# A change to a kernel

A Trainium2 kernel in raw Bass. Each change is traced through the code before it is run; then its result is given, and at the end why.

## The inputs

From the reference program:

~~~python
D_MODEL = 1024
BATCH = 1
SEQ = 128
DEPTH = 2
DEC_BATCH = 1
DEC_SEQ = 512
PAST_LEN = 128
GRID_W = 64
N_EVEN = (DEPTH + 1) // 2
N_ODD = DEPTH // 2
EPS = 1e-6
Q_BLOCK = 128
ROPE_BASE = 10000.0
B_HEADS = 8
B_KV_HEADS = 2
B_HEAD_DIM = 64
A_HEADS = 4
A_QK_DIM = 64
A_V_DIM = 128
A_CHUNK = 64
EVEN_IN = B_HEADS * B_HEAD_DIM + 2 * B_KV_HEADS * B_HEAD_DIM + A_HEADS * (2 * A_QK_DIM + 2 * A_V_DIM) + 4 * A_HEADS
EVEN_MIX = B_HEADS * B_HEAD_DIM + A_HEADS * A_V_DIM
C_HEADS = 8
C_Q_LORA = 384
C_KV_LORA = 256
C_NOPE = 64
C_ROPE = 32
C_V = 64
D_RNN = 512
RG_BLOCKS = 8
RG_BW = D_RNN // RG_BLOCKS
RG_C = 8.0
CONV_W = 4
CONV_LEFT = 2
ODD_IN = C_Q_LORA + C_KV_LORA + C_ROPE + 2 * D_RNN
ODD_MIX = C_HEADS * C_V + D_RNN
N_EXPERTS = 16
EXPERT_FF = 512
EC_CAPACITY = 2
kernel_name = 'hybrid_diffusion_prefix_step'
~~~

The reference program's inputs, by name, type and shape:

~~~text
x_prompt: float32 [1, 128, 1024]
x_sample: float32 [1, 512, 1024]
state_mlstm_C: float32 [1, 1, 2, 4, 64, 128]
state_mlstm_n: float32 [1, 1, 2, 4, 64]
state_mlstm_m: float32 [1, 1, 2, 4]
cache_gqa_k: float32 [1, 1, 128, 2, 64]
cache_gqa_v: float32 [1, 1, 128, 2, 64]
cache_mla_ckv: float32 [1, 1, 128, 256]
cache_mla_krope: float32 [1, 1, 128, 32]
state_rglru_h: float32 [1, 1, 2, 512]
c: float32 [1, 1024]
c_ctx: float32 [1024]
norm1_w: float32 [2, 1024]
norm2_w: float32 [2, 1024]
final_norm_w: float32 [1024]
ada_w: float32 [2, 1024, 6144]
ada_b: float32 [2, 6144]
ev_w_in: float32 [1, 1024, 2320]
ev_w_out: float32 [1, 1024, 1024]
gqa_q_norm: float32 [1, 64]
gqa_k_norm: float32 [1, 64]
mlstm_gate_b: float32 [1, 16]
mlstm_norm_w: float32 [1, 512]
od_w_in: float32 [1, 1024, 1696]
od_w_out: float32 [1, 1024, 1024]
mla_q_norm: float32 [1, 384]
mla_kv_norm: float32 [1, 256]
mla_w_uq: float32 [1, 384, 768]
mla_w_ukv: float32 [1, 256, 1024]
rg_conv_w: float32 [1, 4, 512]
rg_conv_b: float32 [1, 512]
rg_wa: float32 [1, 2, 8, 64, 64]
rg_ba: float32 [1, 2, 512]
rg_wx: float32 [1, 2, 8, 64, 64]
rg_bx: float32 [1, 2, 512]
rg_lambda: float32 [1, 2, 512]
router_w: float32 [2, 1024, 16]
exp_w_gate: float32 [2, 16, 1024, 512]
exp_w_up: float32 [2, 16, 1024, 512]
exp_w_down: float32 [2, 16, 512, 1024]
~~~

## The kernel

This version passes the check below. Parts that the changes do not touch are left out, as marked.

~~~python
import itertools
import math
from contextlib import ExitStack
import concourse.bass as bass
from concourse import mybir
F32 = mybir.dt.float32
F32R = mybir.dt.float32r
U32 = mybir.dt.uint32
I32 = mybir.dt.int32
BF16 = mybir.dt.bfloat16
ALU = mybir.AluOpType
ACT = mybir.ActivationFunctionType
AX = mybir.AxisListType
P = 128
D = 1024
KD = D // P
NS, NP = 512, 128
NT = NS + NP
TILES = NT // P
ST = NS // P
PT = ST
EPS = 1e-6
BH, BKV, BD = 8, 2, 64
# ... lines 24 to 41 left out
class Steps:
    def __init__(self, eng, sem):
        self.eng, self.sem, self.n = eng, sem, 0
    def __call__(self, ins):
        self.n += 1
        ins.then_inc(self.sem, 1)
        return self.n
    def wait(self):
        self.eng.wait_ge(self.sem, self.n)
    def link(self, ins):
        self(ins)
        self.wait()
class Carve:
    def __init__(self, ap, at=0):
        self.ap, self.at = ap, at
    def __call__(self, *dims):
        n = 1
        for d in dims:
            n *= d
        assert self.at + n <= self.ap.shape[1], (self.at, n, self.ap.shape)
        a = self.ap[:, self.at:self.at + n]
        self.at += n
        if len(dims) == 1:
            return a
        names = "abcde"[:len(dims)]
        spec = "p (" + " ".join(names) + ") -> p " + " ".join(names)
        return a.rearrange(spec, **{k: v for k, v in zip(names[1:], dims[1:])})
def build(nc, A, O):
    ctx = ExitStack()
    with ctx:
# ... lines 72 to 79 left out
        def sem(name):
            in_use.append(nc.alloc_semaphore(name))
            return in_use[-1]
# ... lines 83 to 86 left out
        def dram(name, shape):
            return nc.dram_tensor(name, shape, F32, kind="Internal").ap()
# ... lines 89 to 98 left out
        psum = ctx.enter_context(nc.psum_tensor("psum", [P, 8, 512], F32))
# ... lines 100 to 102 left out
        ringf = ring[:, :, :].rearrange("p a b -> p (a b)")
# ... lines 104 to 108 left out
        mc = Carve(small[:, 384:640])
# ... lines 110 to 116 left out
        def piece_source(c, k):
            l, j = CHUNKS[c]
            return A["ada_w"][l, k * P:(k + 1) * P, j * 2048:(j + 1) * 2048]
# ... lines 120 to 124 left out
        def load_bias(sp, c, loaded):
            l, j = CHUNKS[c]
            for g in range(GRP):
                at = j * 2048 + g * 512
                sp.dma_start(modrow[32 * g:32 * g + 2, c % 2, :], A["ada_b"][l:l + 1, at:at + 512].to_broadcast([2, 512])).then_inc(loaded, 16)
        def chunk_rows(dve, own, c, banks):
            for g in range(GRP):
                q = slice(32 * g, 32 * g + 2)
# ... lines 133 to 143 left out
        GR = 52
        def cube(x, at, n):
            return x[:, at:at + KD * n].rearrange("p (k n) -> p k n", k=KD)
        def front_weight(i):
            c, n = FRONT_CUTS[i]
            raw_at = 2 * (i % 2) * 4096
            return cube(ringf, raw_at, n), cube(ring_r, raw_at + 4096, n), cube(ring_r, raw_at, n), A["ev_w_in"][0, :, c:c + n].rearrange("(k p) n -> p k n", p=P)
        R4 = Carve(ringf, 4 * 4096)
# ... lines 152 to 157 left out
        ZEROED = slice(4 * 4096, R4.at)
        nm_r = ring_r[:, R4.at:R4.at + P]
        R4(P)
        one = R4(1)
# ... lines 162 to 167 left out
        XM = Carve(xm[:, :, :].rearrange("p a b -> p (a b)"))
# ... lines 169 to 174 left out
        R2 = Carve(ringf, 2 * 4096)
        qT = R2(4, NT)
# ... lines 177 to 180 left out
        q_pair = xr_r.rearrange("p (h n) -> p h n", h=BH)
# ... lines 182 to 196 left out
        def front():
            s = {n: sem("f0_" + n) for n in ("consts", "cin", "silu", "fixed", "ada", "row_act", "row_dve", "modT", "modcol", "recip", "diag", "tmp", "tmpa", "xhigh",
# ... lines 199 to 202 left out
            s_p = [sem(f"f0_p{i}") for i in range(NMOD)]
            s_ada = [sem(f"f0_ada{k}") for k in range(KD)]
            x_in = [sem(f"f0_x{t}") for t in range(TILES)]
            w_in = [sem(f"f0_w{i}") for i in range(NCUT)]
# ... lines 207 to 219 left out
            def act_done(n):
                return sum(by_act[:n + 1])
            def dve_done(n):
                return sum(by_dve[:n + 1])
# ... lines 224 to 247 left out
            groups = [("kc", PT)] + [(w, t) for t in range(TILES) for w in ("q", "kmq", "mk")]
            def group_copies(g):
                return {"kc": (0, 1), "q": (1, 0), "kmq": (0, 2), "mk": (1, 0)}[groups[g][0]]
            def copied_by(g, who):
                return sum(group_copies(i)[who] for i in range(g + 1))
# ... lines 253 to 256 left out
            def heads(x):
                return x.rearrange("p (h d) -> p h d", d=BD)
            with nc.Block("front") as block:
                @block.sync
                def _(sp):
# ... lines 262 to 264 left out
                    def rope_tables():
                        sp.wait_ge(s["xlow"], TILES)
                        for dst, src in [(tabs, A["rope_b"]), (wqk[:, 0, :], A["gqa_q_norm"].to_broadcast([P, BD])),
                                         (wqk[:, 1, :], A["gqa_k_norm"].to_broadcast([P, BD])), (gtab, A["gate_tab"]), (selpair, A["selpair"]),
                                         (kc, A["cache_gqa_k"][0, 0].rearrange("s h d -> s (h d)"))]:
                            sp.dma_start(dst, src).then_inc(s["tabs"], 16)
                    def late_loads():
                        sp.wait_ge(s["mm"], 4 * TILES)
                        st, sn = A["state_mlstm_C"][0, 0], A["state_mlstm_n"][0, 0]
# ... lines 274 to 278 left out
                        for dst, src in [(vctx, A["cache_gqa_v"][0, 0].rearrange("s h d -> s (h d)")), (masks, A["masks"]), (num_w, A["mlstm_norm_w"].to_broadcast([P, 512]))]:
                            sp.dma_start(dst, src).then_inc(s["late"], 16)
                    sp.dma_start(c_rows[0:KD, :], A["c"].rearrange("a (k p) -> (a k) p", p=P)).then_inc(s["consts"], 16)
                    sp.dma_start(c_rows[KD:2 * KD, :], A["c_ctx"].rearrange("(k p) -> k p", p=P)).then_inc(s["consts"], 16)
                    sp.dma_start(c_rows[2 * KD:3 * KD, :], A["norm1_w"][0].rearrange("(k p) -> k p", p=P)).then_inc(s["consts"], 16)
                    sp.dma_start(c_rows[3 * KD:5 * KD, :], A["ada_b"][0, 0:2 * D].rearrange("(k p) -> k p", p=P)).then_inc(s["consts"], 16)
                    sp.dma_start(ident[:, :], A["ident"]).then_inc(s["consts"], 16)
                    for k in range(KD):
                        sp.dma_start(first_buf[k], piece_source(0, k)).then_inc(s_ada[k], 16)
                    for t in range(TILES):
                        sp.dma_start(xr[:, t, :], A["x_sample"][0, t * P:(t + 1) * P, :] if t < ST else A["x_prompt"][0]).then_inc(x_in[t], 16)
                        if t in (0, 4):
                            sp.dma_start(weights[t // 4][0], weights[t // 4][3]).then_inc(w_in[t // 4], 16)
                    sp.dma_start(gate_b, A["mlstm_gate_b"].to_broadcast([P, 16])).then_inc(s["gb"], 16)
                    sp.wait_ge(s["zero"], 1)
                    with nc.allow_non_contiguous_dma(reason="8 words"):
                        sp.dma_start(S8[0:8, 0:1], A["state_mlstm_m"][0, 0].rearrange("d (h e) -> (d h) e", e=1)).then_inc(s["m0"], 16)
# ... lines 296 to 321 left out
                    sp.dma_start(O[5][0, 0].rearrange("s h d -> s (h d)"), proj[:, PT, C_KB:C_KB + P]).then_inc(s["out"], 16)
                    sp.dma_start(O[6][0, 0].rearrange("s h d -> s (h d)"), proj[:, PT, C_VB:C_VB + P]).then_inc(s["out"], 16)
# ... lines 324 to 328 left out
                def _(pe):
                    def unit(n):
# ... lines 331 to 339 left out
                        tok = slice(t * P, (t + 1) * P)
# ... lines 341 to 357 left out
                    def modcols():
                        pe.wait_ge(s["row_act"], 2)
                        pe.wait_ge(s["row_dve"], 2)
                        for g in range(GRP):
                            q = slice(32 * g, 32 * g + 2)
# ... lines 363 to 441 left out
                def _(act):
                    own = Steps(act, s["aown"])
# ... lines 444 to 483 left out
                    def group(g):
                        what, t = groups[g]
                        b = 4 + g % 2
                        tok = slice(t * P, (t + 1) * P)
                        if what == "q":
                            act.wait_ge(s["group"], g + 1)
                            act.activation(qT[:, :, tok], bank(b).rearrange("p (j c) -> p j c", j=4), ACT.Copy).then_inc(s["g_act"], 1)
# ... lines 491 to 495 left out
                    for what, n in plan:
                        if what == "rows":
                            act.wait_ge(s["ada"], 1)
                            for g in range(2):
                                q = slice(32 * g, 32 * g + 2)
# ... lines 501 to 533 left out
                def _(dve):
                    own = Steps(dve, s["own"])
                    mown = Steps(dve, s["mown"])
                    def apply(t):
# ... lines 538 to 545 left out
                        dve.tensor_tensor(xTl[:, t], xm[:, t % 2, :].rearrange("p (k c) -> p k c", k=KD), xTh[:, :, t * P:(t + 1) * P], ALU.subtract).then_inc(s["xlow"], 1)
# ... lines 547 to 557 left out
                    def weights_low(i):
                        raw, high, low = weights[i][0:3]
                        for k in range(0, KD, 2):
                            dve.wait_ge(s["whigh"], 4 * i + k // 2 + 1)
                            dve.tensor_tensor(low[:, k:k + 2, :], raw[:, k:k + 2, :], high[:, k:k + 2, :], ALU.subtract).then_inc(s["wlow"], 1)
# ... lines 563 to 579 left out
                    def gate(step):
                        both = ((slice(0, 20), P - 1), (slice(32, GR), 0))
                        if step == 1:
                            dve.wait_ge(s["zero"], 1)
                            dve.wait_ge(s["gT"], 1)
                            for q, _ in both:
                                dve.tensor_copy(g_f[q], psum[q, 4, P:2 * P]).then_inc(s["gL"], 1)
                            for q, _ in both:
# ... lines 588 to 592 left out
                            own.link(dve.tensor_tensor(g_f[0:GR], g_m[0:GR], g_b[0:GR], ALU.subtract))
# ... lines 594 to 597 left out
                            own.link(dve.tensor_tensor(g_a[0:GR], g_i[0:GR], g_b[0:GR], ALU.subtract))
# ... lines 599 to 601 left out
                            for q, e in both:
# ... lines 603 to 612 left out
                            dve.sem_inc(s["S"], 1)
                        elif step == 3:
# ... lines 615 to 618 left out
                            for q, e in both:
# ... lines 620 to 625 left out
                            own(dve.tensor_tensor(nm_r[64:64 + GR], g_f[0:GR], nm_r[0:GR], ALU.subtract))
                            dve.wait_ge(s["gE"], 1)
                            for q, e in both:
# ... lines 629 to 636 left out
                    def norm_b(t):
# ... lines 638 to 642 left out
                        own.link(dve.tensor_tensor(heads(qk), heads(qk), r.unsqueeze(2).to_broadcast([P, 10, BD]), ALU.mult))
                        own(dve.tensor_tensor(heads(qk[:, 0:512]), heads(qk[:, 0:512]), wqk[:, 0:1, :].to_broadcast([P, BH, BD]), ALU.mult))
                        own.link(dve.tensor_tensor(heads(qk[:, 512:640]), heads(qk[:, 512:640]), wqk[:, 1:2, :].to_broadcast([P, BKV, BD]), ALU.mult))
                        dve.sem_inc(s["normed"], 1)
                        if t < ST:
                            own.link(dve.tensor_tensor(heads(roped[:, t % 2, :]), heads(qk), tabs[:, t, 0:1, :].to_broadcast([P, 10, BD]), ALU.mult))
# ... lines 649 to 673 left out
                    for what, n in plan:
                        if what == "rows":
                            dve.wait_ge(s["ada"], 1)
                            for g in range(2, GRP):
                                q = slice(32 * g, 32 * g + 2)
# ... lines 679 to 696 left out
                        elif what == "norm_a":
                            dve.wait_ge(s["sq"], n + 1)
                            dve.tensor_reduce(hsum[:, 10 * n:10 * n + 10], heads(roped[:, n % 2, :]), AX.X, ALU.add).then_inc(s["hsum"], 1)
# ... lines 700 to 712 left out
                def _(pool):
                    pool.memset(ringf[:, ZEROED], 0.0).then_inc(s["zero"], 1)
# ... lines 715 to 733 left out
        def mlstm():
            s = {n: sem("ml_" + n) for n in ("kw", "upd", "carry", "qw", "qt", "qc", "ow",
                                             "mask", "E", "st", "W", "inter", "out", "own", "dn", "fwd", "both", "sq", "root",
                                             "last_root", "halves", "ready", "turned", "copied", "h")}
            s2 = Carve(ringf)
# ... lines 739 to 753 left out
            def tile_of(d, i):
                return PT if i == ST else turn_of(d, i)
            def state(d, i):
                return carry[:, d] if i == 0 else CS[:, d, i - 1]
            order = [PT, 0, 1, 2, 3]
            CARRIED = len(steps) - 2
            with nc.Block("mlstm") as block:
                @block.gpsimd
                def _(pool):
                    for n, (d, i) in enumerate(steps):
                        t = turn_of(d, i)
                        if n >= 2:
                            pool.wait_ge(s["qt"], n - 1)
                        pool.tensor_tensor(QW[:, n % 2, :].rearrange("p (h d) -> p h d", d=AQ), proj[:, t, C_QA:C_QA + AH * AQ].rearrange("p (h d) -> p h d", d=AQ),
                                           col(1, d, t, 0, AH).unsqueeze(2).to_broadcast([P, AH, AQ]), ALU.mult).then_inc(s["qw"], 1)
                    for t in range(TILES):
                        pool.tensor_tensor(OA[:, t], OA[:, t], w, ALU.mult).then_inc(s["ow"], 1)
                    halves = Steps(pool, s["halves"])
                    both = (slice(0, 64), slice(64, P))
                    def key_halves(g):
                        own, other = both[g], both[1 - g]
                        halves.link(pool.tensor_copy(k_low[g][own], kT[g][own]))
                        halves(pool.tensor_copy(k_high[g][other], k_low[g][own]))
# ... lines 777 to 790 stand in the diff
                        d, i = sums[u]
                        t = tile_of(d, i)
                        pe.wait_ge(s["kw"], u + 1)
                        if u >= 4:
                            pe.wait_ge(s["carry"], u - 3)
                        for j in range(2):
                            for r in range(2):
                                mm = pe.matmul(psum[r * 64:r * 64 + 64, 4 + u % 4, j * 129:(j + 1) * 129], KW[:, u % 4, 2 * j + r, :],
                                               values_of(t)[:, 2 * j + r, :], start=True, stop=True)
                        mm.then_inc(s["upd"], 1)
                    def turn_query(n):
                        pe.wait_ge(s["qw"], n + 1)
                        if n >= 2:
                            pe.wait_ge(s["qc"], n - 1)
                        for j in range(2):
                            mm = pe.transpose(bank(2 + n % 2)[:, j * P:(j + 1) * P], QW[:, n % 2, j * P:(j + 1) * P], ident[:, :])
                        mm.then_inc(s["qt"], 1)
                    def bounds(i, d):
                        t = order[i]
                        if i:
# ... lines 811 to 818 left out
                    def scores(i):
                        tok = slice(order[i] * P, (order[i] + 1) * P)
# ... lines 821 to 833 left out
                    def from_tile(i, d):
                        t = order[i]
                        pe.wait_ge(s["W"], 2 * i + d + 1)
                        for j in range(2):
                            for r in range(2):
                                mm = pe.matmul(psum[:, 4 + 2 * d + r, j * 129:(j + 1) * 129], E[:, i % 2, d, 2 * r + j, :],
                                               values_of(t)[:, 2 * j + r, :], start=(t == PT and j == 0), stop=(j == 1), skip_group_check=True)
# ... lines 841 to 856 left out
                    for i, t in enumerate(order):
# ... lines 858 to 868 left out
                        if i:
                            pe.wait_ge(s["both"], i)
# ... lines 871 to 875 left out
                def _(act):
# ... lines 877 to 892 left out
                    def squares(i):
                        act.wait_ge(s["both"], i + 1)
# ... lines 895 to 922 left out
                def _(dve):
                    own = Steps(dve, s["own"])
# ... lines 925 to 962 left out
                    def backward(i):
# ... lines 964 to 972 left out
                        ins.then_inc(s["both"], 1)
# ... lines 974 to 979 left out
                    def gated(n):
                        t = order[n]
                        for h in range(AH):
                            sl = slice(h * AV, (h + 1) * AV)
# ... lines 984 to 997 left out
                    own.link(dve.reciprocal(rs[:, 0:4 * last], rs[:, 0:4 * last]))
                    dve.wait_ge(s["ow"], TILES)
                    gated(0)
                    divisors(last, 1)
                    backward(last)
                    for n in range(1, last):
                        gated(n)
                    dve.wait_ge(s["last_root"], 1)
                    own.link(dve.reciprocal(rs[:, 4 * last:4 * TILES], rs[:, 4 * last:4 * TILES]))
                    gated(last)
                @block.sync
                def _(sp):
                    sp.wait_ge(s["carry"], len(sums))
                    for d in range(2):
                        for r in range(2):
                            sp.dma_start(O[2][0, 0, d, r::2].rearrange("j d e -> d j e"), carryp[r * 64:r * 64 + 64, d, :, 0:AV]).then_inc(s["h"], 16)
                            with nc.allow_non_contiguous_dma(reason="words"):
                                sp.dma_start(O[3][0, 0, d, r::2].rearrange("j (d e) -> d j e", e=1), carryp[r * 64:r * 64 + 64, d, :, AV:AV + 1]).then_inc(s["h"], 16)
                    with nc.allow_non_contiguous_dma(reason="words"):
# ... lines 1017 to 1023 stand in the diff
            mx, nb, rsum, rr = (small[:, 300 + 8 * i:300 + 8 * i + NB] for i in range(4))
            units = [(h, t) for h in range(heads) for t in range(TILES)]
            wide = [t < ST for _, t in units]
            N = len(units)
            NSL = len(slots)
            HALF = NT // 2
            ctxT = xm[:, 0, 0:4 * P].rearrange("p (h n) -> p h n", h=4)
            def scores(u):
                b = 2 * (u % 2)
                return psum[:, b:b + 2, 0:HALF] if wide[u] else psum[:, b, short:short + P]
            def rows(u):
                return Pb[:, u % NB, :].rearrange("p (a n) -> p a n", a=2) if wide[u] else Pb[:, u % NB, 0:P]
            def by_act(u):
                return u % TILES == 3
            def wait_rows(eng, u):
                before = (u + TILES - 4) // TILES
                if by_act(u):
                    eng.wait_ge(s["na"], before + 1)
                else:
                    eng.wait_ge(s["n"], u - before + 1)
            with nc.Block(name) as block:
                @block.sync
                def _(sp):
                    if "sync" in extra:
                        extra["sync"](sp, s["p"])
                @block.tensor
                def _(pe):
                    def turn(u):
                        h, t = units[u]
                        wait_rows(pe, u)
                        if u >= 1:
                            pe.wait_ge(s["c0"], u)
# ... lines 1056 to 1080 stand in the diff
                                for n, k in enumerate(parts):
                                    mm = pe.matmul(psum[:, b + a, 0:w.stop - w.start], q_of(h, t), k[:, w], start=(n == 0), stop=(n == len(parts) - 1))
                            mm.then_inc(s["s"], 1)
# ... lines 1084 to 1092 stand in the diff
                        extra["vector"](dve)
                    own = Steps(dve, s["own"])
                    def take(pair):
                        dve.wait_ge(s["o"], pair + 1)
                        dve.tensor_copy(xT[:, pair, 0:NS], psum[:, 6, :]).then_inc(s["out"], 1)
                        dve.tensor_copy(xT[:, pair, NS:NT], psum[:, 7, 0:P]).then_inc(s["out"], 1)
                    for i in range(N + NB - 1):
                        if i < N:
                            dve.wait_ge(s["s"], i + 1)
                            own.link(dve.tensor_reduce(mx[:, i % NB:i % NB + 1], scores(i), AX.XY if wide[i] else AX.X, ALU.max))
                            if i >= NB:
                                dve.wait_ge(s["p"], i - NB + 1)
                            dve.tensor_scalar(nb[:, i % NB:i % NB + 1], mx[:, i % NB:i % NB + 1], -scale, None, ALU.mult).then_inc(s["max"], 1)
                        if 1 <= i <= N:
                            u = i - 1
                            dve.wait_ge(s["p"], u + 1)
                            if u >= NB:
                                wait_rows(dve, u - NB)
                            dve.reciprocal(rr[:, u % NB:u % NB + 1], rsum[:, u % NB:u % NB + 1]).then_inc(s["sum"], 1)
                        if i >= NB - 1:
                            u = i - NB + 1
                            h, t = units[u]
                            dve.wait_ge(s["t"], u + 1)
                            if t == 0 and h >= NSL:
                                dve.wait_ge(s["o"], (h - NSL) // 2 + 1)
                            if wide[u]:
                                dve.tensor_copy(slots[h % NSL][:, :, t * P:(t + 1) * P], psum[:, 4:6, :].rearrange("p a (b c) -> p (a b) c", c=P)[:, 0:TILES, :]).then_inc(s["c0"], 1)
                            else:
# ... lines 1121 to 1127 stand in the diff
                def _(act):
                    if "scalar" in extra:
                        extra["scalar"](act)
                    for i in range(N + NB - 1):
                        if i < N:
                            act.wait_ge(s["max"], i + 1)
                            if i >= NB:
                                act.wait_ge(s["t"], i - NB + 1)
                            act.activation(rows(i), scores(i), ACT.Exp, bias=nb[:, i % NB:i % NB + 1], scale=scale,
                                           accum_out=rsum[:, i % NB:i % NB + 1]).then_inc(s["p"], 1)
                        if 1 <= i <= N and by_act(i - 1):
                            u = i - 1
                            act.wait_ge(s["sum"], u + 1)
                            act.activation(Pb[:, u % NB, :], Pb[:, u % NB, :], ACT.Copy, scale=rr[:, u % NB:u % NB + 1]).then_inc(s["na"], 1)
# ... lines 1142 to 1149 stand in the diff
                        w = NT if wide[u] else P
                        pool.tensor_scalar(Pb[:, u % NB, 0:w], Pb[:, u % NB, 0:w], rr[:, u % NB:u % NB + 1], None, ALU.mult).then_inc(s["n"], 1)
        idx = sb("idx", [CAP, NE], I32)
        gate = sb("gate", [CAP, NE])
        wv = ringf[:, 0:2 * 4096].rearrange("p (k n) -> p k n", k=KD)
        wv_low = ring_r[:, 0:2 * 4096].rearrange("p (k n) -> p k n", k=KD)
        wv_high = ring_r[:, 2 * 4096:4 * 4096].rearrange("p (k n) -> p k n", k=KD)
        def out_loads(l, w_out, s):
            def issue(sp, scored):
                sp.dma_start(wv, w_out.rearrange("(k p) n -> p k n", p=P)).then_inc(s["w"], 16)
                if l == 0:
                    for cond in range(2):
                        sp.dma_start(hold[:, cond, :], mod_rows[l, cond:cond + 1, 2 * D:3 * D].to_broadcast([P, D])).then_inc(s["gm"], 16)
                for t in range(TILES):
                    if l == 0:
                        sp.wait_ge(scored, TILES * (((t + 1) * D - 1) // NT + 1))
                    if l:
                        src = x_rows[t * P:(t + 1) * P, :]
                    else:
                        src = A["x_sample"][0, t * P:(t + 1) * P, :] if t < ST else A["x_prompt"][0]
                    sp.dma_start(xr[:, t, :], src).then_inc(s["x"], 16)
                if l:
                    for cond in range(2):
                        sp.dma_start(hold[:, cond, :], mod_rows[l, cond:cond + 1, 2 * D:3 * D].to_broadcast([P, D])).then_inc(s["gm"], 16)
            return issue
# ... lines 1175 to 1186 left out
        def load_weights(sp, l, m, ready):
            n, e = EXPERT_ORDER[m]
            src = A[EXPERT_W[n]][l, e].rearrange("(p k) n -> p (k n)", p=P)
            sp.dma_start(wraw[m % NSLOT][:, :], src).then_inc(ready[m % NSLOT], 16)
        def expert_semaphores(l):
            return [sem(f"x{l}_w{i}") for i in range(NSLOT)]
        def out_and_route(l, early, ready):
            s = {n: sem(f"o{l}_{n}") for n in ("mods", "mm", "gx", "x", "sq", "root", "own", "xm", "turned", "copied",
                                              "lg", "mx", "ex", "pt", "pown", "recip", "aff", "affT", "top", "it", "st", "row0", "row1",
                                              "whigh", "wlow", "xhigh", "xlow")}
            cs = Carve(projf)
# ... lines 1198 to 1206 left out
            xh = Carve(proj_r, cs.at)(2, KD, P)
# ... lines 1208 to 1210 left out
            trunk = (slice(0, ST), slice(PT, TILES))
            with nc.Block(f"out_{l}") as block:
                @block.sync
                def _(sp):
# ... lines 1215 to 1217 left out
                    sp.dma_start(nw, A["norm2_w"][l:l + 1, :].to_broadcast([P, D])).then_inc(s["mods"], 16)
                    with nc.allow_non_contiguous_dma(reason="64-byte rows"):
                        sp.dma_start(rw, A["router_w"][l].rearrange("(k p) e -> p k e", p=P)).then_inc(s["mods"], 16)
                    for m in range(2):
                        load_weights(sp, l, m, ready)
                    for t in range(TILES):
# ... lines 1224 to 1227 left out
                        if t == PT:
# ... lines 1229 to 1235 left out
                def _(pe):
                    def product(t, h):
# ... lines 1238 to 1242 left out
                        for k in range(KD):
                            if u == 0 and k % 2 == 0:
                                pe.wait_ge(s["wlow"], k // 2 + 1)
                            cut = slice(h * 512, (h + 1) * 512)
# ... lines 1247 to 1279 left out
                    product(PT, 0)
                    turn(ST - 1)
                    logits(ST - 1)
                    product(PT, 1)
                    turn_affinities(0)
                    turn(PT)
                    logits(PT)
# ... lines 1287 to 1291 left out
                def _(dve):
                    own = Steps(dve, s["own"])
# ... lines 1294 to 1310 left out
                    def softmax_start(c):
# ... lines 1312 to 1314 left out
                        dve.tensor_tensor(soft[:, q], v, mxs[:, q].unsqueeze(2).to_broadcast([P, q.stop - q.start, NE]), ALU.subtract).then_inc(s["mx"], 1)
# ... lines 1316 to 1334 left out
                    def rows_low(t):
                        dve.wait_ge(s["xhigh"], t + 1)
                        dve.tensor_tensor(xT_r.rearrange("p (k n) -> p k n", k=KD)[:, :, t * P:(t + 1) * P], xT[:, :, t * P:(t + 1) * P], xh[:, t % 2],
                                          ALU.subtract).then_inc(s["xlow"], 1)
                    rows_low(0)
                    for q in range(4):
                        dve.wait_ge(s["whigh"], q + 1)
                        dve.tensor_tensor(wv_low[:, 2 * q:2 * q + 2, :], wv[:, 2 * q:2 * q + 2, :], wv_high[:, 2 * q:2 * q + 2, :], ALU.subtract).then_inc(s["wlow"], 1)
                    rows_low(1)
                    dve.wait_ge(early["gm"], 32)
                    dve.wait_ge(early["x"], 16 * TILES)
                    for t in range(ST):
                        residual(t, 0)
                        if 1 <= t < PT:
# ... lines 1349 to 1359 left out
                    dve.wait_ge(s["root"], PT + 1)
                    own.link(dve.reciprocal(rstd[:, PT:TILES], rstd[:, PT:TILES]))
                    dve.wait_ge(s["turned"], 2 * (PT - 1))
                    dve.wait_ge(s[f"row{PT % 2}"], 16 * (PT // 2))
                    dve.scalar_tensor_tensor(out=xm[:, PT % 2, :], in0=xr[:, PT, :], scalar=rstd[:, PT:TILES], in1=mods[:, 1, 1, :],
# ... lines 1365 to 1377 left out
                def _(pool):
                    own = Steps(pool, s["pown"])
                    pool.wait_ge(early["gm"], 32)
                    pool.wait_ge(early["x"], 16 * TILES)
                    pool.wait_ge(s["mods"], 16 * 6)
                    for h in range(2):
                        half = slice(h * 512, (h + 1) * 512)
                        pool.wait_ge(s["pt"], h + 1)
                        own.link(pool.tensor_tensor(g2[:, h, :], g2[:, h, :], hold[:, 1, half], ALU.mult))
                        pool.tensor_tensor(xr[:, PT, half], xr[:, PT, half], g2[:, h, :], ALU.add).then_inc(s["x"], 1)
                    pool.wait_ge(s["recip"], 1)
                    pool.tensor_tensor(xm[:, PT % 2, :], xm[:, PT % 2, :], mods[:, 1, 0, :], ALU.add).then_inc(s["xm"], 1)
                @block.scalar
                def _(act):
# ... lines 1392 to 1410 left out
                    act.wait_ge(early["w"], 16)
# ... lines 1412 to 1414 left out
                    for t in range(TILES):
                        if 1 <= t < PT:
# ... lines 1417 to 1419 left out
                        if t < PT:
                            root(t)
                    for h in range(2):
                        act.wait_ge(s["mm"], 2 * PT + h + 1)
                        act.activation(g2[:, h, :], bank((2 * PT + h) % 4), ACT.Copy).then_inc(s["pt"], 1)
                        if h == 0:
                            exponent(0)
                    root(PT)
                    turn_copy(PT)
                    exponent(1)
        y_last, ids, idf = ringf[:, 4096:5120], ringf[:, 5760:6400], ringf[:, 6400:6401]
        pick_last, y_high, y_low = ring_r[:, 5120:5760], ring_r[:, 6408:7432], ring_r[:, 2560:3584]
        def last_result(pe, t, b):
            for h in range(2):
                part = slice(h * 512, (h + 1) * 512)
# ... lines 1435 to 1437 left out
        def experts(l, ready, following, x_in):
            s = {n: sem(f"x{l}_{n}") for n in ("g2", "gat0", "gat1", "xT", "xH", "xL", "hs", "hid", "hT", "hH", "hL",
                                              "ys", "ye", "sc", "high", "low", "half", "mm", "ids", "idf", "lasthigh", "last")}
            M = len(EXPERT_ORDER)
            cs = Carve(projf)
# ... lines 1443 to 1445 left out
            cr = Carve(proj_r, cs.at)
# ... lines 1447 to 1458 left out
            with nc.Block(f"experts_{l}") as block:
                @block.sync
                def _(sp):
# ... lines 1462 to 1473 left out
                    sp.dma_start(ids[0:CAP, :], A["token_ids"].to_broadcast([CAP, NT])).then_inc(s["ids"], 16)
# ... lines 1475 to 1566 left out
                def _(act):
# ... lines 1568 to 1615 left out
                    for c in range(2):
                        part = slice(c * 512, (c + 1) * 512)
# ... lines 1618 to 1620 left out
                def _(dve):
                    def weights_low(m):
                        for h in range(2):
                            dve.wait_ge(s["high"], 2 * m + h + 1)
                            dve.tensor_tensor(low_of(m, h), raw_of(m, h), high_of(m, h), ALU.subtract).then_inc(s["low"], 1)
                    def turn_low(e):
                        for h in range(2):
                            dve.wait_ge(s["xH"], 2 * e + h + 1)
                            dve.tensor_tensor(xgT[:, 1, 4 * h:4 * h + 4, :], bank(h)[:, 0:4 * CAP].rearrange("p (k c) -> p k c", k=4),
                                              xgT[:, 0, 4 * h:4 * h + 4, :], ALU.subtract).then_inc(s["xL"], 1)
                    def hidden_low(e):
                        dve.wait_ge(s["hH"], e + 1)
                        dve.tensor_tensor(hidT[:, 1], bank(6)[:, 0:FB * CAP].rearrange("p (k c) -> p k c", k=FB), hidT[:, 0], ALU.subtract).then_inc(s["hL"], 1)
# ... lines 1634 to 1660 left out
                    for c in range(2):
                        part = slice(c * 512, (c + 1) * 512)
                        dve.scalar_tensor_tensor(out=y_last[0:CAP, part], in0=bank(4 + c)[0:CAP, :], scalar=gate[:, NE - 1:NE], in1=g2[0:CAP, part],
                                                 op0=ALU.mult, op1=ALU.mult).then_inc(s["last"], 1)
                    for c in range(2):
                        part = slice(c * 512, (c + 1) * 512)
                        dve.wait_ge(s["lasthigh"], c + 1)
                        dve.tensor_tensor(y_low[0:CAP, part], y_last[0:CAP, part], y_high[0:CAP, part], ALU.subtract)
        pc = Carve(projf)
# ... lines 1670 to 1680 left out
        wuq = Carve(ringf)(3, CH * CQK)
        xmf = xm[:, :, :].rearrange("p a b -> p (a b)")
        modf = modrow[:, :, :].rearrange("p a b -> p (a b)")
        gate_tiles = [(ringf, 8192 + 1280 * n) for n in range(2)] + [(ringf, 2560 + 1280 * n) for n in range(4)] + [(holdf, 0), (xmf, 0)]
        Rt = [x[:, a:a + NT] for x, a in gate_tiles]
        It = [x[:, a + NT:a + 2 * NT] for x, a in gate_tiles]
        th = [holdf[:, 1280:1280 + NT], xmf[:, 1280:1280 + NT]] + [ringf[:, 20736 + NT * n:20736 + NT * (n + 1)] for n in range(6)]
        nq, nkv, tq = ringf[:, 7680:7680 + CQL], modf[:, NT:NT + CKVL], modf[:, 0:NT]
        ck_rows = ringf[:, 12032:12288]
        qT2 = Carve(projf)(CH, NT)
        SLOT_C = [projf[:, 5120 + 2560 * i:7680 + 2560 * i].rearrange("p (j n) -> p j n", j=TILES) for i in range(2)]
        kT2 = Carve(ringf, 10752)(CH, NT + P)
        v2 = [ringf[:, 8192 + 512 * n:8704 + 512 * n] for n in range(TILES)] + [xmf[:, 512:1024]]
        MLA_TOP = 16896
        Qr = Carve(ringf, MLA_TOP)(TILES, CH * CQK)
        xrc = Carve(xr[:, :, :].rearrange("p a b -> p (a b)"))
        cqT, ckvT = xrc(3, NT), xrc(2, NT + P)
        xtc = Carve(xT[:, 0:4, :].rearrange("p a b -> p (a b)"))
        ra, rb = xtc(ST, CH * CROPE), xtc(ST, CH * CROPE)
        ROWS = [("rg_conv_w", 16), ("rg_conv_b", 4), ("rg_ba", 8), ("rg_bx", 8), ("rg_lambda", 8), ("state_rglru_h", 8)]
        NROW = 5 * KD + sum(c for _, c in ROWS)
# ... lines 1702 to 1706 left out
        def odd_weight(i):
            c, n, raw_at, high_at = ODD_CUTS[i]
            return cube(ringf, raw_at, n), cube(ring_r, high_at, n), cube(ring_r, raw_at, n), A["od_w_in"][0, :, c:c + n].rearrange("(k p) n -> p k n", p=P)
        odd_w = [odd_weight(i) for i in range(len(ODD_CUTS))]
        def odd_ahead():
            s = {n: sem("n1a_" + n) for n in ("rows", "turnrows", "par", "own", "whigh", "w0", "w1", "w2")}
            def sync_first(sp):
                for cond in range(2):
                    sp.dma_start(prow[2 * KD * cond:2 * KD * (cond + 1), :], mod_rows[1, cond, 0:2 * D].rearrange("(k p) -> k p", p=P)).then_inc(s["rows"], 16)
                sp.dma_start(prow[4 * KD:5 * KD, :], A["norm1_w"][1].rearrange("(k p) -> k p", p=P)).then_inc(s["rows"], 16)
                for nm, c in ROWS:
                    a = A[nm]
# ... lines 1719 to 1734 left out
            def vector_before(dve):
                own = Steps(dve, s["own"])
# ... lines 1737 to 1743 left out
                for k in range(0, KD, 2):
                    dve.wait_ge(s["whigh"], k // 2 + 1)
                    dve.tensor_tensor(lo[:, k:k + 2, :], raw[:, k:k + 2, :], high[:, k:k + 2, :], ALU.subtract)
            return {"sync_first": sync_first, "sync_last": sync_last, "tensor_last": tensor_last, "scalar_last": scalar_last,
                    "vector_before": vector_before}
        def odd_front(x_in):
            s = {n: sem("n1_" + n) for n in ("zero", "rg", "tabs", "wxg", "ck", "kvw", "wuq", "whigh", "wlow", "diag", "tmpa", "ab", "sel", "add", "sc", "q",
                                             "ssq", "root", "recip", "turned", "tmp", "xhigh", "xlow", "mm", "act", "dve", "own", "aown",
                                             "conv", "gmm", "sg", "y", "ex", "b", "sqrt", "h", "sum", "gelu", "fin", "cend",
# ... lines 1753 to 1765 left out
            units += [("po0", PT, 0)] + [("po1", t, 0) for t in range(TILES)]
# ... lines 1767 to 1771 left out
            def act_done(n):
                return n + 1 - sum(by_dve[:n + 1])
            def dve_done(n):
                return sum(by_dve[:n + 1])
# ... lines 1776 to 1796 left out
            with nc.Block("odd_front") as block:
                @block.sync
                def _(sp):
                    sp.wait_ge(s["zero"], 1)
                    for d in range(2):
                        for kind, nm in enumerate(("rg_wa", "rg_wx")):
                            for r in range(2):
                                b4 = rgbd.rearrange("p (d w f) n -> p d w f n", d=2, w=2)
                                sp.dma_start(b4[r * 64:r * 64 + 64, d, kind, :, r * 64:r * 64 + 64],
                                             A[nm][0, d].rearrange("(f r) a b -> r a f b", r=2)[r]).then_inc(s["rg"], 16)
                    for dst, src in [(tabs_c, A["rope_c"]), (nq, A["mla_q_norm"].to_broadcast([P, CQL])), (nkv, A["mla_kv_norm"].to_broadcast([P, CKVL])),
                                     (kr_rows, A["cache_mla_krope"][0, 0])]:
# ... lines 1809 to 1811 left out
                    sp.dma_start(ck_rows, A["cache_mla_ckv"][0, 0]).then_inc(s["ck"], 16)
                    sp.wait_ge(s["gmm"], 16)
                    u4 = A["mla_w_ukv"][0].rearrange("(k p) (h u d) -> k u p h d", p=P, u=2, d=CNOPE)
# ... lines 1815 to 1818 left out
                    sp.dma_start(wuq, A["mla_w_uq"][0].rearrange("(k p) n -> p k n", p=P)).then_inc(s["wuq"], 16)
                    sp.wait_ge(s["norm"], TILES)
                    sp.dma_start(O[7][0, 0], po[:, PT, CQL:CQL + CKVL]).then_inc(s["out"], 16)
                    sp.dma_start(O[8][0, 0], po[:, PT, KR0:KR0 + CROPE]).then_inc(s["out"], 16)
# ... lines 1823 to 1953 left out
                def _(act):
                    own = Steps(act, s["aown"])
# ... lines 1956 to 2015 left out
                    for what, n in plan:
# ... lines 2017 to 2075 left out
                        elif what == "qt":
                            if n == 0:
                                act.wait_ge(s["out"], 16 * 2)
                                act.wait_ge(s["sum"], 4)
# ... lines 2080 to 2084 left out
                def _(dve):
                    own = Steps(dve, s["own"])
                    def apply(t):
# ... lines 2088 to 2096 left out
                        dve.tensor_tensor(xTl[:, t], xm[:, t % 2, :].rearrange("p (k c) -> p k c", k=KD), xTh[:, :, t * P:(t + 1) * P], ALU.subtract).then_inc(s["xlow"], 1)
                    def weights_low(i):
                        raw, high, low = odd_w[i][0:3]
                        for k in range(0, KD, 2):
                            if i >= 2:
                                dve.wait_ge(s["whigh"], 4 * (i - 2) + k // 2 + 1)
                            dve.tensor_tensor(low[:, k:k + 2, :], raw[:, k:k + 2, :], high[:, k:k + 2, :], ALU.subtract).then_inc(s["wlow"], 1)
# ... lines 2104 to 2199 left out
                def _(pool):
# ... lines 2201 to 2222 left out
                    for f in range(4):
                        pool.tensor_tensor(xT[:, 4 + f, :], xg[:, f, :], th[2 * f], ALU.mult).then_inc(s["sum"], 1)
        def final_norm(x_in):
            s = {n: sem("f_" + n) for n in ("w", "sel", "add", "sq", "root", "recip", "y", "out")}
            cs = Carve(projf)
# ... lines 2228 to 2230 left out
            with nc.Block("final_norm") as block:
                @block.sync
                def _(sp):
                    sp.dma_start(nw, A["final_norm_w"].rearrange("(a n) -> a n", a=1).to_broadcast([P, D])).then_inc(s["w"], 16)
# ... lines 2235 to 2257 left out
                        dve.tensor_tensor(xr[:, t, :], xr[:, t, :], psum[:, SEL_BANK[t]:SEL_BANK[t] + 2, :].rearrange("p a n -> p (a n)"), ALU.add).then_inc(s["add"], 1)
                    add(0)
                    add(1)
                    for t in range(TILES):
                        dve.wait_ge(s["root"], t + 1)
                        dve.reciprocal(rstd[:, t:t + 1], rstd[:, t:t + 1]).then_inc(s["recip"], 1)
                        if t == 0:
                            dve.wait_ge(s["w"], 16)
                        dve.wait_ge(s["recip"], t + 1)
                        dve.scalar_tensor_tensor(out=xr[:, t, :], in0=xr[:, t, :], scalar=rstd[:, t:t + 1], in1=nw, op0=ALU.mult, op1=ALU.mult).then_inc(s["y"], 1)
                        if t + 2 < TILES:
                            add(t + 2)
        front()
        mlstm()
        clear_semaphores()
        def even_keys(h, t):
            keys = slice(0, NT) if t < ST else slice(NT - P, NT + P)
            return [k[h // 4][:, keys] for k in (k_high, k_low)]
        def even_values(h, t, j):
            g = h // 4
# ... lines 2278 to 2288 stand in the diff
        experts(0, ready, odd_ahead(), x_in)
        odd_front(x_in)
        clear_semaphores()
        early = {n: sem("e1_" + n) for n in ("w", "gm", "x")}
        tmp = Carve(ringf, MLA_TOP)
        slots = SLOT_C + [tmp(TILES, NS), tmp(TILES, NS)]
        attention("mla", CH, CQK ** -0.5, lambda h, t: qT2[0:CQK, h, t * P:(t + 1) * P],
                  lambda h, t: [kT2[0:CQK, h, 0:NT] if t < ST else kT2[0:CQK, h, NT:NT + P]],
                  lambda h, t, j: v2[j if t < ST else TILES][:, h * CV:(h + 1) * CV], slots, tmp, extra={"sync": out_loads(1, A["od_w_out"][0], early)})
        ready = expert_semaphores(1)
        out_and_route(1, early, ready)
        x_in = [sem(f"x2_in{t}") for t in range(TILES)]
        experts(1, ready, None, x_in)
        final_norm(x_in)
def tables():
    import numpy as np
    def rope(half):
        inv = (np.float32(10000.0) ** (-np.arange(half, dtype=np.float32) / np.float32(half))).astype(np.float32)
        t = np.arange(NS)
# ... lines 2308 to 2319 left out
    for d in range(2):
        for t in range(TILES):
            for h in range(AH):
                p = 32 * d + AH * t + h
                step = t if t == PT or d == 0 else ST - 1 - t
# ... lines 2325 to 2333 left out
def kernel(**inputs):
# ... lines 2335 to 2338 left out
    arrays, A = {}, {}
    for name, a in [*inputs.items(), *tables().items()]:
        a = np.ascontiguousarray(a)
        arrays[f"in_{name}_dram"] = a
        A[name] = nc.dram_tensor(f"in_{name}_dram", a.shape, mybir.dt.from_np(a.dtype), kind="ExternalInput").ap()
    O = [nc.dram_tensor(f"out_{i}_dram", shape, F32, kind="ExternalOutput").ap() for i, shape in enumerate(OUTS)]
    build(nc, A, O)
    r = run_bass_kernel_spmd(nc, [arrays], core_ids=[0])
    return tuple(r.results[0][f"out_{i}_dram"] for i in range(len(OUTS)))
~~~

## The check

Each version is built for the chip and then run in the instruction-level simulator with its race detector on. The run must end, and the outputs must be finite and agree with the reference within bounds. A version can fail by a data race, a semaphore race, a deadlock, NaN or inf, wrong values, a read of memory that it has not written, or a refusal by the build. The simulator fills memory that was never written with NaN and refuses most reads of bytes that still belong to an earlier tile.

## Change 1, to the kernel above

~~~diff
--- before.py
+++ after.py
@@ -777,14 +777,10 @@
                         halves.link(pool.tensor_tensor(k_low[g][own], kT[g][own], k_low[g][own], ALU.subtract))
                         halves(pool.tensor_copy(k_high[g][own], kT[g][own]))
                         halves.link(pool.tensor_copy(k_low[g][other], k_low[g][own]))
-                    def query_halves(g):
-                        own, other = both[g], both[1 - g]
-                        four = slice(4 * g, 4 * g + 4)
-                        halves.link(pool.tensor_copy(q_pair[own, four], qT[own]))
-                        halves.link(pool.tensor_tensor(q_pair[other, four], qT[own], q_pair[own, four], ALU.subtract))
-                    for g in range(2):
-                        key_halves(g)
-                        query_halves(g)
+                    key_halves(0)
+                    halves.link(pool.tensor_copy(q_pair[0:64, 0:4], qT[0:64]))
+                    halves.link(pool.tensor_tensor(q_pair[64:P, 0:4], qT[0:64], q_pair[0:64, 0:4], ALU.subtract))
+                    key_halves(1)
                 @block.tensor
                 def _(pe):
                     def add_sum(u):
@@ -1017,7 +1013,7 @@
                         sp.dma_start(O[4][0, 0].rearrange("d (h e) -> (d h) e", e=1), mn8[0:8]).then_inc(s["h"], 16)
                     sp.wait_ge(s["h"], 16 * 9)
         def attention(name, heads, scale, q_of, k_of, v_of, slots, tmp, extra=None, short=0):
-            s = {n: sem(f"{name}_{n}") for n in ("s", "max", "p", "sum", "n", "na", "t", "c0", "o", "out", "own")}
+            s = {n: sem(f"{name}_{n}") for n in ("s", "max", "p", "sum", "n", "na", "t", "c0", "o", "out", "own", "halves")}
             extra = extra or {}
             NB = 4
             Pb = tmp(NB, NT)
@@ -1056,25 +1052,27 @@
                         for j in range(TILES if wide[u] else 1):
                             mm = pe.transpose(psum[:, 4 + j // 4, (j % 4) * P:(j % 4 + 1) * P], Pb[:, u % NB, j * P:(j + 1) * P], ident[:, :])
                         mm.then_inc(s["t"], 1)
-                    def values(pair):
-                        done = TILES * (2 * pair + 2)
-                        pe.wait_ge(s["c0"], done)
-                        if pair >= 1:
-                            pe.wait_ge(s["out"], 2 * pair)
-                        for j in range(TILES):
-                            for r in range(2):
-                                h = 2 * pair + r
-                                pe.matmul(psum[64 * r:64 * r + 64, 6, :], v_of(h, 0, j), slots[h % NSL][:, j, :], start=(j == 0), stop=(j == TILES - 1))
+                    def values(pair, j):
+                        if j == 0:
+                            pe.wait_ge(s["c0"], TILES * (2 * pair + 2))
+                            if pair >= 1:
+                                pe.wait_ge(s["out"], 2 * pair)
                         for r in range(2):
                             h = 2 * pair + r
-                            mm = pe.matmul(psum[64 * r:64 * r + 64, 7, 0:P], v_of(h, PT, 0), ctxT[:, h % 4, :], start=True, stop=True)
-                        mm.then_inc(s["o"], 1)
+                            if j < TILES:
+                                pe.matmul(psum[64 * r:64 * r + 64, 6, :], v_of(h, 0, j), slots[h % NSL][:, j, :], start=(j == 0), stop=(j == TILES - 1))
+                            else:
+                                mm = pe.matmul(psum[64 * r:64 * r + 64, 7, 0:P], v_of(h, PT, 0), ctxT[:, h % 4, :], start=True, stop=True)
+                        if j == TILES:
+                            mm.then_inc(s["o"], 1)
                     for i in range(N + NB - 1):
                         if i < N:
                             h, t = units[i]
                             b = 2 * (i % 2)
                             if i >= 2:
                                 pe.wait_ge(s["p"], i - 1)
+                            if "gpsimd" in extra and t == 0 and h >= 4:
+                                pe.wait_ge(s["halves"], 2 * (h - 3))
                             parts = k_of(h, t)
                             for a in range(2 if wide[i] else 1):
                                 w = slice(a * HALF, (a + 1) * HALF) if wide[i] else slice(0, short + P)
@@ -1084,9 +1082,11 @@
                         if i >= NB - 1:
                             u = i - NB + 1
                             turn(u)
-                            if u % (2 * TILES) == 1 and u > 1:
-                                values(u // (2 * TILES) - 1)
-                    values(heads // 2 - 1)
+                            pair, j = u // (2 * TILES) - 1, u % (2 * TILES) - 1
+                            if pair >= 0 and 0 <= j <= TILES:
+                                values(pair, j)
+                    for j in range(TILES + 1):
+                        values(heads // 2 - 1, j)
                 @block.vector
                 def _(dve):
                     if "vector" in extra:
@@ -1121,7 +1121,7 @@
                                 if h >= 4:
                                     dve.wait_ge(s["o"], (h - 4) // 2 + 1)
                                 dve.tensor_copy(ctxT[:, h % 4, :], psum[:, 4, 0:P]).then_inc(s["c0"], 1)
-                            if u % (2 * TILES) == 4 and u > 4:
+                            if u % (2 * TILES) == 8 and u > 8:
                                 take(u // (2 * TILES) - 1)
                     take(heads // 2 - 1)
                 @block.scalar
@@ -1142,8 +1142,12 @@
                 @block.gpsimd
                 def _(pool):
                     if "gpsimd" in extra:
-                        extra["gpsimd"](pool)
+                        halves = Steps(pool, s["halves"])
                     for u in range(N):
+                        if "gpsimd" in extra and u % TILES == 0 and u // TILES < 4:
+                            if u:
+                                pool.wait_ge(s["n"], u - (u + TILES - 4) // TILES)
+                            extra["gpsimd"](pool, halves, u // TILES)
                         if by_act(u):
                             continue
                         pool.wait_ge(s["sum"], u + 1)
@@ -2278,11 +2282,14 @@
             if t < ST and j == 0:
                 return vctx[:, g * 64:g * 64 + 64]
             return proj[:, (j - 1) if t < ST else PT, C_VB + g * 64:C_VB + g * 64 + 64]
+        def later_queries(pool, halves, j):
+            halves.link(pool.tensor_copy(q_pair[64:P, 4 + j], qT[64:P, j]))
+            halves.link(pool.tensor_tensor(q_pair[0:64, 4 + j], qT[64:P, j], q_pair[64:P, 4 + j], ALU.subtract))
         early = {n: sem("e0_" + n) for n in ("w", "gm", "x")}
         tmp = Carve(ringf, ML_AT)
         slots = [proj[:, :, 0:512], proj[:, :, C_QA:C_QA + 512], tmp(TILES, NS), tmp(TILES, NS)]
         attention("gqa", BH, BD ** -0.5, lambda h, t: q_pair[:, h, t * P:(t + 1) * P],
-                  even_keys, even_values, slots, Carve(ringf, 5 * 4096), extra={"sync": out_loads(0, A["ev_w_out"][0], early)}, short=P)
+                  even_keys, even_values, slots, Carve(ringf, 5 * 4096), extra={"sync": out_loads(0, A["ev_w_out"][0], early), "gpsimd": later_queries}, short=P)
         ready = expert_semaphores(0)
         out_and_route(0, early, ready)
         x_in = [sem(f"x1_in{t}") for t in range(TILES)]
~~~

### Trace

**1. The hunks, in order.**
- mlstm pool: `query_halves` is dissolved. Group 0 of `q_pair` stays between `key_halves(0)` and `key_halves(1)`; group 1 (heads 4 to 7) leaves the block.
- attention: a new semaphore `halves` for each call.
- PE: `values(pair)` becomes `values(pair, j)`, j = 0..5, on PSUM banks 6 and 7; there is a new wait on `halves` before scores at t = 0 for h >= 4.
- PE loop: one piece per unit at u % 10 = 1..6, with the last pair after the loop.
- DVE: `take` moves from u % 10 == 4 to u % 10 == 8.
- pool: `later_queries` runs at u = 0, 5, 10, 15, from u = 5 on behind a wait on `n`.
- gqa call: `later_queries` is defined and passed; it reads `qT[64:P, j]` and writes `q_pair[:, 4 + j]`.

**2. mlstm pool.** For g = 0 the old code had own = 0:64, other = 64:P, four = 0:4. The new literals `q_pair[0:64, 0:4]` and `q_pair[64:P, 0:4]` are the same. `both` is still defined for `key_halves`. The block's last pool instruction is now `halves.link(pool.tensor_copy(k_low[g][other], k_low[g][own]))`, a link, so all pool writes are waited for. The removed links guarded only the removed instructions.

**3. later_queries contents.** For g = 1 the old code copied `qT[64:P]` (4 × 640) to `q_pair[64:P, 4:8]`, then wrote the difference to partitions 0:64. The new code takes one j each time: `q_pair[64:P, 4 + j]` from `qT[64:P, j]`, shape [64, 640], and the difference from the same operands. j = 0..3 covers heads 4..7 exactly. Both inputs start at partition 64, the output at 0, all in SBUF and with no PSUM operand, which GpSimd could not touch. The second instruction reads what the first wrote, and the link between them waits for the increment. That meets the Trainium skill's GPSIMD page, on which consecutive Pool instructions are no barrier between cores.

**4. Pool waits.** At u = 5 the wait is n >= 5 - 6//5 = 4; units 0, 1, 2, 4 have incremented `n` (unit 3 is on ACT), so 4 is reached. At u = 10: 10 - 11//5 = 8. At u = 15: 15 - 16//5 = 12. Each is the pool's own earlier count, so none can block for ever. At u = 0 there is no wait. `halves` reaches 2, 4, 6, 8.

**5. PE waits on halves.** `2 * (h - 3)` gives 2, 4, 6, 8 at units 20, 25, 30, 35. These values are issued before pool units 0, 5, 10, 15, fifteen or more units earlier. Could the pool be stuck behind the PE there? Pool unit 15 needs `sum` 16, hence score 15, which precedes score 35 on the PE. There is no cycle. Only the pool increments `halves`, one at a time with a wait each, so a value has a single meaning.

**6. q_pair against the loads into xr.** `q_pair` is a view of `xr_r`, while `sp.dma_start(xr[:, t, :], src)` writes during attention. Thresholds are 5 × (((t+1)·1024 - 1)//640 + 1): 10, 20, 25, 35, 40, passed `s["p"]`.
- Tile 1 covers columns 1024..2047 (heads 1 to 3), so no late head is touched.
- Tile 2 covers 2048..3071 (heads 3 and 4) and waits for p >= 25, after all head 4 scores.
- Tile 3 covers 3072..4095 (heads 4 to 6) and waits for 35; tile 4 waits for 40.

Each late pool write precedes `halves`, then the score matmul, `s`, `max`, `p`, and the load. The chain closes for heads 4 to 7.

**7. Is qT still intact during attention?** `qT = R2(4, NT)` occupies `ringf` 8192..10751. The sync load `wv` takes 0..8191, which ends just below. `Pb` starts at 5·4096 = 20480. `wv_high` (8192..16383) is used only in `out_0` and `out_1`, later blocks. The remaining tenants are slots 2 and 3, `Carve(ringf, ML_AT)`, 5120 words, written from unit 10 on, while `qT[64:P, 2]` and `[64:P, 3]` are read at units 10 and 15. `ML_AT` is set in left-out lines, so this overlap cannot be settled on the page. No printed line places it inside `qT`.

**8. values, first trip.** u = 11..16 gives pair 0, j = 0..5. At u = 11 it waits c0 >= 10; `turn(11)` already waited c0 >= 11. j = 0..4 issues both r for bank 6 with start at j = 0 and stop at j = 4; j = 5 issues bank 7 and increments `o`. `mm` is assigned at j == TILES before its use. The increment sits on the last matmul, and the tensor-engine page states that matmuls complete in program order, so bank 6 is finished too.

**9. Can the interleaved work disturb open accumulation in bank 6?** Between pieces the PE writes scores to banks 0..3 and transposes to 4 and 5. The skill's PSUM page limits `first_mm` clearing to its own bank and written quadrants. r = 0 and r = 1 use partitions 0:64 and 64:128, which are disjoint quadrants. The partial sums survive.

**10. Slots and ctxT while values is slower.** Pair 0 reads slots 0 and 1 until u = 16. DVE rewrites slot 0 at u = 20 after o >= (4-4)//2 + 1 = 1. At u = 24 `ctxT` index 0 also waits o >= 1. Head 6, u = 30, waits o >= 2, supplied by the PE at u = 26. The producer always comes before the consumer's unit.

**11. take and the reverse order.** `take(0)` at u = 18 waits o >= 1 (PE u = 16); `take(1)` at 28; `take(2)` at 38 waits o >= 3 (PE u = 36). `values(1, 0)` at u = 21 waits out >= 2, supplied at DVE u = 18, which needs only t >= 19 and s >= 22, both before PE u = 21 (i = 24). `values(3, 0)` waits c0 >= 40 and out >= 6; DVE gives these at u = 39 and 38. The final `take(3)` follows. Banks 6 and 7 are never written before the preceding copies finish.

**12. The mla call.** Its `extra` lacks "gpsimd", so the undefined `halves` variable is guarded by `"gpsimd" in extra`, tested first. NSL is 4 there too, so the counts of steps 8 to 11 apply. One extra unused semaphore is small growth; the running total lies in left-out lines.

**13. Weighing.** No race, cycle or altered value was found. The riskiest new access is the late read of `qT` with the late write of `q_pair`. The xr loads are closed by `sp.wait_ge(scored, ...)` and the scores by `pe.wait_ge(s["halves"], 2 * (h - 3))`. The unprinted `ML_AT` is the remaining doubt. The forecast is a pass.

Verdict before the run: it passes the check (chance of passing: 85 in 100).

### Result

The version passed the check. It also gave the right result on a Trainium2 chip.

## Why change 1 passed

A near version failed with a data race:

~~~text
RaceCondition: Serialization hazard (Pool instruction with Q7 core 0 reading SBUF partitions 64-79 then Pool instruction with Q7 core 4 reading SBUF partitions 64-79): the earlier instruction is Pool instruction #55 and engine Pool is only synchronized with Pool instructions through #54 when the current instruction issues; two Q7 cores both reading, or both writing, the same 16 SBUF partitions at the same time can corrupt data and hang the Pool engine (seen on trn2 hardware). Make the Pool engine wait for the earlier instruction's completion before it issues the current one.
Earlier instruction:
[cut]
~~~

From that version to this one:

~~~diff
--- before.py
+++ after.py
@@ -1146,4 +1146,6 @@
                     for u in range(N):
                         if "gpsimd" in extra and u % TILES == 0 and u // TILES < 4:
+                            if u:
+                                pool.wait_ge(s["n"], u - (u + TILES - 4) // TILES)
                             extra["gpsimd"](pool, halves, u // TILES)
                         if by_act(u):
@@ -2283,5 +2285,5 @@
         def later_queries(pool, halves, j):
             halves.link(pool.tensor_copy(q_pair[64:P, 4 + j], qT[64:P, j]))
-            halves(pool.tensor_tensor(q_pair[0:64, 4 + j], qT[64:P, j], q_pair[64:P, 4 + j], ALU.subtract))
+            halves.link(pool.tensor_tensor(q_pair[0:64, 4 + j], qT[64:P, j], q_pair[64:P, 4 + j], ALU.subtract))
         early = {n: sem("e0_" + n) for n in ("w", "gm", "x")}
         tmp = Carve(ringf, ML_AT)
~~~

The place most likely to break is where the half-partition Pool work of `later_queries` meets the full-partition scaling of `Pb`. In a Pool compute instruction the Q7 cores are counted from the operand's start partition. Reading `qT[64:P, j]`, core 0 therefore reads partitions 64-79, while in `pool.tensor_scalar(Pb[:, u % NB, 0:w], ...)` core 4 does. The rule comes from the message: two cores both reading, or both writing, the same 16 partitions at once are a hazard, and the Pool engine must wait in between.

The near version counted the subtraction with `halves(...)` and did not wait. Its message has core 0 first, then core 4, with Pool synchronized only through #54. Likely #54 is the linked copy, #55 the subtraction, and the current instruction the following `tensor_scalar`; the pair is not named in the printed part. `halves.link(pool.tensor_tensor(q_pair[0:64, 4 + j], ...` closes that direction.

The opposite direction, scaling and then `later_queries`, is closed by `pool.wait_ge(s["n"], u - (u + TILES - 4) // TILES)`, with 4, 8 and 12 at u = 5, 10 and 15: exactly the Pool scalings issued so far. A version lacking only that wait: not run. At u = 0 the final `halves.link` of `key_halves(1)` precedes it.

The trace in hindsight. The forecast was right, but the trace reached it without the central hazard. Step 4 recounted the `n` waits correctly yet asked only whether they block. Step 3 justified the first link by the read after write and gave no reason for the second. Step 13 named another risk.

False: step 10, "Pair 0 reads slots 0 and 1 until u = 16"; the last slot read is j = 4 at u = 15, and u = 16 reads `ctxT`. False: step 11, "needs only t >= 19 and s >= 22"; that DVE trip also waits p >= 18 and p >= 21, the rows of unit 16, and o >= 1. None of these alters the outcome.

Step 7 rested on the left-out `ML_AT`; the passing check reported no such overlap as a race.

To carry over. When Pool instructions on operands starting at partition 64 are moved among Pool instructions starting at partition 0, check that the Pool engine waits for completion at both changeovers, even where the data are unrelated.
